# A change to a kernel

A Trainium2 kernel in Tile. Each change is traced through the code before it is run; then its result is given, and at the end why.

## The inputs

From the reference program:

~~~python
D_MODEL = 1024
BATCH = 1
SEQ = 256
DEPTH = 1
PLE_DIM = 256
EPS = 1e-6
SSD_HEADS = 16
SSD_HEAD_DIM = 64
SSD_INNER = SSD_HEADS * SSD_HEAD_DIM
SSD_GROUPS = 2
SSD_STATE = 64
SSD_CONV = 4
SSD_CHUNK = 128
SSD_CONV_CH = SSD_INNER + 2 * SSD_GROUPS * SSD_STATE
ATT_HEADS = 16
ATT_HEAD_DIM = 64
ATT_INNER = ATT_HEADS * ATT_HEAD_DIM
MOBA_BLOCK = 256
MOBA_TOPK = 3
MOBA_QCHUNK = 16
ROPE_THETA = 10000.0
IN_SPLITS = (SSD_INNER, SSD_CONV_CH, SSD_HEADS, ATT_INNER, ATT_INNER, ATT_INNER, D_MODEL, D_MODEL)
IN_WIDTH = 7440
N_GROUPS = 4
EXPERTS_PER_GROUP = 8
TOPK_IN_GROUP = 2
D_EXPERT = 256
CHUNK = 64
HEAD_SIZE = 64
D_RWKV = D_MODEL
N_RWKV_HEADS = D_RWKV // HEAD_SIZE
D_CONV = D_MODEL
CONV_WIDTH = 31
D_DECAY_LORA = 64
D_AAA_LORA = 64
D_GATE_LORA = 128
D_FF = 4 * D_MODEL
N_BRANCHES = 2
RMS_EPS = 1e-6
LN_EPS = 1e-5
GN_EPS = 64e-5
DECAY_OFFSET = 0.5
COL_RKV = 3 * D_RWKV
COL_GLU = 2 * D_CONV
COL_GATE = N_BRANCHES * D_MODEL
_drawn_inputs = setup_inputs
def setup_inputs(seed=0):
    out = dict(first_inputs(seed))
    for name, value in second_inputs(seed + 1).items():
        if name != "x":
            out[name + "_2"] = value
    return out
def setup_inputs(seed=0):
    import zlib
    import numpy as np
    out = dict(_drawn_inputs(seed))
    spreads = {}
    factors = {'b_router_group': 8.0,
     'b_router_expert': 3.037,
     'ple_norm_w': 5.988,
     'b_gate_2': 3.402,
     'aaa_a0_2': 4.016,
     'k_k_2': 47.617,
     'k_a_2': 3.591,
     'ln_x_g_2': 4.08,
     'ln_x_b_2': 8.0,
     'conv_b_2': 4.31,
     'conv_ln_g_2': 3.192,
     'conv_ln_b_2': 8.0,
     'norm_ff_g_2': 3.181}
    for name, (base, spread) in spreads.items():
        noise = np.random.default_rng([zlib.crc32(name.encode()), seed]).standard_normal(out[name].shape)
        drawn = base * np.exp(spread * noise) if base else spread * noise
        out[name] = __import__('jax').numpy.asarray(drawn.astype(out[name].dtype))
    for name, factor in factors.items():
        out[name] = (out[name] * factor).astype(out[name].dtype)
    return out
~~~

## The kernel

This version passes the check below. Parts that the changes do not touch are left out, as marked.

~~~python
from contextlib import ExitStack
import numpy as np
import concourse.bass as bass
import concourse.tile as tile
from concourse import mybir
from concourse._compat import with_exitstack
F32 = mybir.dt.float32
F32R = mybir.dt.float32r
BF = mybir.dt.bfloat16
I32 = mybir.dt.int32
AF = mybir.ActivationFunctionType
ALU = mybir.AluOpType
AX = mybir.AxisListType
T = 256
# ... lines 15 to 59 left out
        self.at = {}
        self.n = 0
    def add(self, name, width):
        self.at[name] = (self.n, width)
# ... lines 64 to 132 left out
class Net:
# ... lines 134 to 139 left out
        self.ps = ec(tc.tile_pool(name="ps", bufs=4, space=bass.MemoryType.PSUM))
        self.uid = 0
        self.rr = 0
    def pool(self, name, bufs=1, side="left"):
        return self.tc.tile_pool(name=name, bufs=bufs, side=side, reuse_waits="tile")
    def streams(self, name, raw, wsp):
        st = ExitStack()
        self.raw, self.wsp = (st.enter_context(self.pool(name + n, b)) for n, b in (("raw", raw), ("wsp", wsp)))
# ... lines 148 to 159 left out
    def a8(self, dt=F32, shape=(128, 8, 256), s="a"):
        return self.act.tile(list(shape), dt, name=self.name(s), tag="a8", bufs=self.na8)
    def t2(self, shape=(128, 512), dt=F32, s="t", bufs=6):
        return self.tmp.tile(list(shape), dt, name=self.name(s), tag="t2", bufs=bufs)
    def small(self, shape, dt=F32, s="s", bufs=8):
        n = int(np.prod(shape[1:]))
        assert n <= 64
        return self.tmp.tile(list(shape), dt, name=self.name(s), tag="sm", bufs=14)
    def bank(self, shape=(128, 512), tag="A", s="ps", dt=F32):
        return self.ps.tile(list(shape), dt, name=self.name(s), tag=tag, bufs=4)
    def P(self, name, j=0, n=1):
        o, w = self.off["p"][name]
        return self.par[:, o + j:o + j + n]
# ... lines 173 to 177 left out
    def fetch(self, src, shape=(128, 2, 512)):
        r = self.raw.tile(list(shape), F32, name=self.name("raw"), tag="raw")
        self.nc.sync.dma_start(r, src)
        return r
    def split(self, r):
        nc = self.nc
        hi = self.wsp.tile(list(r.shape), F32R, name=self.name("whi"), tag="whi")
        lo = self.wsp.tile(list(r.shape), F32R, name=self.name("wlo"), tag="wlo")
        nc.scalar.activation(hi, r, AF.Copy)
        nc.vector.tensor_sub(lo, r, hi.bitcast(F32))
        return hi, lo
# ... lines 189 to 191 left out
    def pin(self, on=True):
# ... lines 193 to 197 left out
    def feat(self, xh, xl, src, n=4, tag="A", pieces=None, pin=lambda i: None):
        nc = self.nc
        out = [self.bank((128, 256), tag) for _ in range(n)]
        for k0, kn, hi, lo in (self.pieces(src, 128 * n) if pieces is None else pieces):
            for f in range(n):
                c = slice(f * 128, f * 128 + 128)
                for k in range(kn):
                    kt = k0 + k
# ... lines 206 to 211 left out
        for k0, kn, hi, lo in self.pieces(src):
            self.tok_piece(out, xh, xl, k0, k0, kn, hi, lo, 7, pin)
        return out
    def tok_piece(self, out, xh, xl, x0, k0, kn, hi, lo, last, pin=lambda i: None):
        nc = self.nc
        for tt in range(2):
            s = slice(tt * 128, tt * 128 + 128)
            for k in range(kn):
                kt = k0 + k
# ... lines 221 to 224 left out
        V = self.nc.vector
        V.tensor_scalar(r.bitcast(I32), v.bitcast(I32), -0.5, 1597463007.0, op0=ALU.mult, op1=ALU.add)
        for _ in range(3):
# ... lines 228 to 240 left out
        self.rsqrt(ss, r, self.small(tuple(ss.shape), s="sd"))
# ... lines 242 to 253 left out
        V = nc.vector
# ... lines 255 to 257 left out
        V.tensor_scalar(k, f, float(np.log2(np.e)), MAGIC, op0=ALU.mult, op1=ALU.add)
        V.tensor_scalar(k, k, MAGIC, None, op0=ALU.subtract)
# ... lines 260 to 266 left out
        V.tensor_scalar(p, f, c[8], None, op0=ALU.mult)
# ... lines 268 to 270 left out
        V.tensor_scalar(e, k, 127.0, 8388608.0, op0=ALU.add, op1=ALU.mult)
        V.scalar_tensor_tensor(out, p, 1.0, e.bitcast(F32), op0=ALU.add, op1=ALU.mult)
    def diag(self, r, n=2):
        out = []
        for tt in range(n):
# ... lines 276 to 279 left out
    def transpose_chunk(self, X, c, xh, xl, wcol=None, dg=None):
        nc = self.nc
        for fp in range(2 * c, 2 * c + 2):
# ... lines 283 to 295 left out
            else:
                for f in range(2):
                    ft = 2 * fp + f
                    nc.scalar.activation(xh[:, ft, :], ps[:, f, :], AF.Copy, scale=self.P(wcol, ft))
                    nc.vector.scalar_tensor_tensor(xl[:, ft, :], ps[:, f, :], self.P(wcol, ft),
                                                   xh[:, ft, :].bitcast(F32), op0=ALU.mult, op1=ALU.subtract)
    def load_consts(self):
        nc, a = self.nc, self.a
        self.X = self.cst.tile([128, 2, 1024], F32, name="X", tag="xp")
        for tt in range(2):
# ... lines 306 to 310 left out
        self.ident = self.C("ident")
    def rope_tables(self):
# ... lines 313 to 316 left out
        nc.gpsimd.tensor_copy(self.identb, self.ident)
# ... lines 318 to 322 left out
        posf = self.t2((128, 256), s="posf")
        nc.vector.tensor_copy(posf, pos)
        ang = self.t2((128, 256), s="ang")
        nc.vector.tensor_scalar(ang, posf, self.C("invf"), None, op0=ALU.mult)
        k = self.t2((128, 256), s="k")
# ... lines 328 to 338 left out
        self.sinT = self.act.tile([128, 256], F32, name="sinT", tag="sinT")
        self.cosT = self.act.tile([128, 256], F32, name="cosT", tag="cosT")
        s = self.t2((128, 256), s="sn")
# ... lines 342 to 347 left out
    def conv4(self, ps, ft, out):
        nc = self.nc
        t = self.t2((128, 256), s="cv")
        nc.scalar.activation(t, ps, AF.Identity, scale=self.P("convw", 30 + ft), bias=self.P("convb", ft))
        for j in range(2, -1, -1):
            sh = 3 - j
            nc.vector.scalar_tensor_tensor(t[:, sh:], ps[:, :T - sh], self.P("convw", 10 * j + ft), t[:, sh:],
# ... lines 355 to 358 left out
        V = nc.vector
# ... lines 360 to 362 left out
        V.tensor_tensor(t, t, x, op=ALU.min)
        self.exp_small(u, t, shape)
        V.tensor_scalar(t, u, 2.0, None, op0=ALU.add)
# ... lines 366 to 374 left out
        V.scalar_tensor_tensor(acc, s, 2.0, acc, op0=ALU.mult, op1=ALU.mult)
        V.tensor_scalar(t, x, 0.0, None, op0=ALU.max)
        V.tensor_tensor(out, acc, t, op=ALU.add)
    def ssd(self, xh, xl):
        nc, a = self.nc, self.a
        V, PE, S = nc.vector, nc.tensor, nc.scalar
        xbc = self.a8(s="xbc")
# ... lines 382 to 385 left out
        def held(name):
            if name not in hold:
                hold[name] = self.a8(shape=(128, 2, 1024) if name == "xdt" else (128, 8, 256), s=name)
# ... lines 389 to 392 left out
        def steps():
# ... lines 394 to 396 left out
            dtT = self.t2((16, 256), s="dtT")
# ... lines 398 to 400 left out
            for tt in range(2):
                PE.transpose(ps[:, 16 * tt:16 * tt + 16], dtT[:, tt * 128:tt * 128 + 128], self.ident[:16, :16])
# ... lines 403 to 406 left out
            self.exp_small(A, self.P("alog", 0, 16), (128, 16))
# ... lines 408 to 427 left out
        def xdts(tt):
            xdt = held("xdt")
            for q in range(2):
                ps = self.bank((128, 512), "B")
                for f in range(4):
                    PE.transpose(ps[:, f * 128:f * 128 + 128], xbc[:, 4 * q + f, tt * 128:tt * 128 + 128], self.ident)
# ... lines 434 to 436 left out
        def heads(hp):
# ... lines 438 to 440 left out
            for j in range(2):
# ... lines 442 to 448 left out
                E = self.act.tile([128, 384], F32, name=self.name("E"), tag="E", bufs=3)
# ... lines 450 to 458 left out
            t = self.t2((128, 256), s="yt")
            V.scalar_tensor_tensor(t, xbc[:, hp, :], self.P("dskip", hp), py, op0=ALU.mult, op1=ALU.add)
            nc.gpsimd.tensor_mul(yg[:, hp, :], t, zs[:, hp, :])
        def norm():
            yg = held("zs")
            ps = self.bank((128, 2, 2), "B")
            for g in range(2):
                sq = [self.t2((128, 2, 256), s="sq") for _ in range(2)]
# ... lines 467 to 472 left out
            va, r, t = (self.small((128, 2, 2), s="va") for _ in range(3))
            V.tensor_scalar(va, ps, 1.0 / 512, 1e-6, op0=ALU.mult, op1=ALU.add)
            self.rsqrt(va, r, t)
            for g in range(2):
                ps = self.spread(r, g)
                for f in range(4):
                    ft = 4 * g + f
                    V.scalar_tensor_tensor(yg[:, ft, :], yg[:, ft, :], self.P("snw", ft), ps, op0=ALU.mult, op1=ALU.mult)
        return {"X": project, "T": steps, "Z": gate, "W": decay, "D": xdts, "Y": heads, "N": norm}, held
    def split_act(self, y, yh, yl, eng=None):
        for f in range(0, 8, 4):
            s = slice(f, f + 4)
            self.nc.scalar.activation(yh[:, s, :], y[:, s, :], AF.Copy)
            (eng or self.nc.gpsimd).tensor_sub(yl[:, s, :], y[:, s, :], yh[:, s, :].bitcast(F32))
    def rope(self, src):
        nc = self.nc
        sw = self.a8(s="sw")
# ... lines 490 to 501 left out
    def attention(self, xh, xl):
        nc, a = self.nc, self.a
        V, PE, S = nc.vector, nc.tensor, nc.scalar
        scale = 0.125
        hold = {}
        def held(name):
            if name not in hold:
                hold[name] = self.a8(F32R if name in ("ah", "al") else F32,
                                     (128, 2, 1024) if name == "v" else (128, 8, 256), s=name)
            return hold[name]
        def project(i, name):
            def f(c):
                raw = held(name)
                for f, ps in enumerate(self.feat(xh, xl, a["w_qkv"][2 * i + c])):
                    S.activation(raw[:, 4 * c + f, :], ps, AF.Copy)
# ... lines 517 to 519 left out
        def values(c):
            v = held("v")
            for tt, ps in enumerate(self.toks(xh, xl, a["w_qkv"][4 + c])):
                S.activation(v[:, tt, 512 * c:512 * c + 512], ps, AF.Copy)
        def heads(hp):
            q, k, v, yh, yl = (held(n) for n in ("q", "k", "v", "ah", "al"))
            ps = [self.bank((128, 384), "B") for _ in range(2)]
# ... lines 527 to 538 left out
            P = self.act.tile([128, 1024], F32, name=self.name("P"), tag="P", bufs=2)[:, 0:768].rearrange(
                "p (j t) -> p j t", j=2)
            for j in range(2):
                S.activation(P[:, j, 0:128], ps[j][:, 0:128], AF.Exp, scale=scale, bias=m[:, j:j + 1],
                             accum_out=z[:, j:j + 1])
                S.activation(P[:, j, 128:384], ps[j][:, 128:384], AF.Exp, scale=scale, bias=m[:, 2 + j:3 + j],
# ... lines 545 to 547 left out
            for j in range(2):
                V.tensor_scalar(P[:, j, 0:128], P[:, j, 0:128], z[:, j:j + 1], None, op0=ALU.mult)
                V.tensor_scalar(P[:, j, 128:384], P[:, j, 128:384], z[:, 2 + j:3 + j], None, op0=ALU.mult)
                pt = self.bank((128, 384), "B")
                for b in range(3):
                    PE.transpose(pt[:, b * 128:b * 128 + 128], P[:, j, b * 128:b * 128 + 128], self.ident)
                Pt = self.act.tile([128, 384], F32, name=self.name("Pt"), tag="E", bufs=3)
                V.tensor_copy(Pt, pt)
# ... lines 556 to 559 left out
            S.activation(yh[:, hp, :], py, AF.Copy)
            V.tensor_sub(yl[:, hp, :], py, yh[:, hp, :].bitcast(F32))
        return {"q": project(0, "q"), "k": project(1, "k"), "R": turn, "v": values, "A": heads}, held
    def branch(self, M, c, first, yh, yl, wg, wy, xh, xl):
# ... lines 564 to 566 left out
        for ps in self.toks(xh, xl, wg[c]):
            g = self.t2(s="g")
            nc.scalar.activation(g, ps, AF.Sigmoid)
            gs.append(g)
        for tt, ps in enumerate(self.toks(yh, yl, wy[c])):
# ... lines 572 to 576 left out
    def mix1(self):
        nc, a = self.nc, self.a
        V, S = nc.vector, nc.scalar
        X = self.X
        ss = self.small((128, 2), s="ss")
        for tt in range(2):
            self.square_sum(X[:, tt, :], ss[:, tt:tt + 1], dve=bool(tt))
        dg = self.diag(self.rstd_of(ss))
        xh, xl = self.a8(F32R, s="xh"), self.a8(F32R, s="xl")
# ... lines 586 to 593 left out
        parts["P"] = self.expert_early
        self.wi, self.early = 0, []
        M = None
        for tok in PROG1.split():
            op, arg = tok[0], [int(n) for n in tok[1:]]
            if op == "S":
                sh, sl = self.a8(F32R, s="sh"), self.a8(F32R, s="sl")
                self.split_act(ssd("zs"), sh, sl)
            elif op == "B":
                M = M or self.a8(shape=(128, 2, 1024), s="M")
                self.branch(M, arg[0], True, sh, sl, a["w_g"], a["w_sso"], xh, xl)
            elif op == "C":
                self.branch(M, arg[0], False, att("ah"), att("al"), a["w_g"][2:], a["w_ato"], xh, xl)
# ... lines 607 to 615 stand in the diff
        self.hT = [self.mw.tile([128, 4, 256], F32, name=f"hT{c}", tag="mw") for c in range(2)]
        self.wr = self.c1.tile([128, 8, 36], F32, name="wr")
        nc.gpsimd.dma_start(self.wr, a["w_r"])
        for c in range(2):
            s = slice(512 * c, 512 * c + 512)
            xr = []
            for tt in range(2):
                t = self.t2(s="xr")
                nc.gpsimd.dma_start(t, a["x"][:, tt, s])
                xr.append(t)
            for tt, ps in enumerate(self.toks(mh, ml, a["w_o"][c])):
                V.tensor_add(X1[:, tt, s], ps, xr[tt])
                self.square_sum(X1[:, tt, s], self.ss1[:, tt, c:c + 1])
            self.hT_chunk(X1, c)
        self.X1 = X1
        self.tap("X1", X1)
    def hT_chunk(self, X, c):
        nc = self.nc
        for fp in range(2 * c, 2 * c + 2):
            ps = self.bank((128, 2, 256), "B")
            for f in range(2):
                ft = 2 * fp + f
                for tt in range(2):
                    nc.tensor.transpose(ps[:, f, tt * 128:tt * 128 + 128], X[:, tt, ft * 128:ft * 128 + 128],
                                        self.ident)
            for f in range(2):
                ft = 2 * fp + f
                if f:
                    nc.vector.tensor_scalar(self.hT[c][:, ft % 4, :], ps[:, f, :], self.P("mnw", ft), None, op0=ALU.mult)
                else:
                    nc.scalar.activation(self.hT[c][:, ft % 4, :], ps[:, f, :], AF.Copy, scale=self.P("mnw", ft))
    def first_max(self, v, shape, m, name):
        nc = self.nc
        V = nc.vector
        V.tensor_reduce(m, v, axis=AX.X, op=ALU.max)
# ... lines 651 to 654 left out
        for _ in shape[1:-1]:
# ... lines 656 to 658 left out
        V.tensor_tensor(eq, v, bc(m), op=ALU.is_equal)
        V.scalar_tensor_tensor(eq, eq, -64.0, io, op0=ALU.mult, op1=ALU.add)
        V.tensor_reduce(ix, eq, axis=AX.X, op=ALU.min)
        V.tensor_tensor(oh, eq, bc(ix), op=ALU.is_equal)
        return oh
    def route(self, hT, r):
        nc, a = self.nc, self.a
        V, PE, S = nc.vector, nc.tensor, nc.scalar
        wr = self.wr
        ps = self.bank((128, 2, 36), "B")
        for tt in range(2):
            for kt in range(8):
                PE.matmul(ps[:, tt, :], hT[kt // 4][:, kt % 4, tt * 128:tt * 128 + 128], wr[:, kt, :], start=(kt == 0),
                          stop=(kt == 7))
        L = self.c1.tile([128, 2, 36], F32, name="L")
        for tt in range(2):
            V.scalar_tensor_tensor(L[:, tt, :], ps[:, tt, :], r[:, tt:tt + 1], self.P("rbias", 0, 36), op0=ALU.mult,
# ... lines 676 to 686 left out
        V.scalar_tensor_tensor(e2, o1, NEG, el, op0=ALU.mult, op1=ALU.add)
# ... lines 688 to 695 left out
        V.tensor_tensor(ge, gl, gm.unsqueeze(2).to_broadcast(list(g4)), op=ALU.subtract)
        S.activation(ge, ge, AF.Exp)
        V.tensor_reduce(gs, ge, axis=AX.X, op=ALU.add)
# ... lines 699 to 703 left out
        V.tensor_scalar(w1, w2, 1.0, None, op0=ALU.add)
# ... lines 705 to 710 left out
        V.tensor_tensor(o1, o1, b8(w1), op=ALU.mult)
        V.tensor_tensor(o2, o2, b8(w2), op=ALU.mult)
# ... lines 713 to 716 left out
        ps = self.bank((128, 3, 32), "B")
# ... lines 718 to 727 left out
    def overflow(self, acc, comb, rank, cnti):
        nc, a, tc = self.nc, self.a, self.tc
        V, PE, S = nc.vector, nc.tensor, nc.scalar
        cv = nc.values_load(cnti[0:1, 0:1], min_val=0, max_val=256)
        with tc.If(cv > 32):
            wo = [self.c1.tile([128, 2, 36], F32, name=f"wo{i}") for i in range(2)]
            V.memset(wo[0], 0.0)
            V.scalar_tensor_tensor(wo[0][:, :, 0:32], rank, 32.0, comb[:, :, 0:32], op0=ALU.is_gt, op1=ALU.mult)
# ... lines 736 to 750 stand in the diff
                            nc.gpsimd.dma_start(wd[kt][h], a["w_dn"][bass.ds(q, 1), kt, h, e // 2, :, e % 2, :].rearrange(
                                "o p n -> (o p) n"))
                    for tt in range(2):
                        g = self.act.tile([128, 384], F32, name=self.name("go"), tag="E", bufs=3)
                        S.activation(g[:, 0:256], gu[tt][:, 0:256], AF.Silu, scale=comb[:, tt, 32:33])
                        V.scalar_tensor_tensor(g[:, 0:256], g[:, 0:256], wo[0][:, tt, e:e + 1], gu[tt][:, 256:512],
                                               op0=ALU.mult, op1=ALU.mult)
                        for f in range(2):
                            PE.transpose(pt[:, f * 128:f * 128 + 128], g[:, f * 128:f * 128 + 128], self.ident)
                        gT = self.act.tile([128, 384], F32, name=self.name("gT"), tag="E", bufs=3)
                        V.tensor_copy(gT[:, 0:256], pt)
                        for h in range(2):
                            for kt in range(2):
                                PE.matmul(acc[tt][h], gT[:, kt * 128:kt * 128 + 128], wd[kt][h], start=False, stop=False,
# ... lines 765 to 767 left out
    def expert_fetch(self):
        a, n = self.a, self.wi
# ... lines 770 to 772 left out
        if tag != "a8":
            w = pool().tile([128, 2, 512], F32, name=self.name("we"), tag=tag)
        elif self.half is None:
            self.half = self.a8(shape=(128, 4, 512), s="we")
# ... lines 777 to 780 left out
        self.wi += 1
        self.early.append(w)
    def expert_early(self, *n):
        for _ in range(int("".join(map(str, n)))):
            self.expert_fetch()
    def expert_piece(self):
        if not self.early:
            self.expert_fetch()
        return self.early.pop(0)
    def moe(self):
# ... lines 791 to 797 stand in the diff
        comb, rank, cnti = self.route(self.hT, r)
        wsl, rsl = (self.c1.tile([128, 8], F32, name=n) for n in ("wsl", "rsl"))
        acc = [[self.bank(tag="A", s="acc") for _ in range(2)] for _ in range(2)]
        for h in range(2):
            for tt in range(2):
                PE.matmul(acc[tt][h], self.ident, X1[:, tt, 512 * h:512 * h + 512], start=True, stop=False,
                          skip_group_check=True)
        io = self.C("iota")[:, None, :].to_broadcast([128, 4, 32])
        def gather(q):
# ... lines 807 to 811 left out
            xg = self.act.tile([128, 8, 128], F32, name=self.name("xg"), tag="P", bufs=2)
            for f4 in range(2):
                ps = self.bank((128, 4, 128), "B")
                for f in range(4):
                    ft = 4 * f4 + f
                    for tt in range(2):
                        PE.matmul(ps[:, f, :], X1[:, tt, ft * 128:ft * 128 + 128], Pm[:, tt, :], start=(tt == 0),
                                  stop=(tt == 1))
                V.tensor_mul(xg[:, 4 * f4:4 * f4 + 4, :], ps,
                             self.P("mnw", 4 * f4, 4).unsqueeze(2).to_broadcast([128, 4, 128]))
            return Pm, xg
        def slots(q, Pm):
# ... lines 824 to 826 left out
            for tt in range(2):
                PE.transpose(ps[:, 64 + 128 * tt:192 + 128 * tt], Pm[:, tt, :], self.ident)
            wm = self.small((128, 32), s="wm")
            V.tensor_mul(wm, ps[:, 0:32], self.C("smask")[:, 32 * q:32 * q + 32])
            V.tensor_copy(rsl[:, q:q + 1], ps[:, 32:33])
            V.tensor_reduce(wsl[:, q:q + 1], wm, axis=AX.X, op=ALU.add)
            V.tensor_mul(wsl[:, q:q + 1], wsl[:, q:q + 1], rsl[:, q:q + 1])
            PT = self.act.tile([128, 256], F32R, name=self.name("PT"), tag=("pos", "row")[q % 2])
# ... lines 835 to 840 stand in the diff
                PT = slots(q, Pm)
            gu = self.bank(tag="B")
            for kt in range(8):
                w = [self.expert_piece() for i in range(2)]
                for e in range(4):
                    PE.matmul(gu[32 * e:32 * e + 32, :], xg[:, kt, 32 * e:32 * e + 32], w[e // 2][:, e % 2, :],
                              start=(kt == 0), stop=(kt == 7), skip_group_check=True)
# ... lines 848 to 852 left out
            g = self.act.tile([128, 384], F32, name=self.name("ge"), tag="E", bufs=3)
            S.activation(g[:, 0:256], gu[:, 0:256], AF.Silu, scale=rsl[:, q:q + 1])
            V.scalar_tensor_tensor(g[:, 0:256], g[:, 0:256], wsl[:, q:q + 1], gu[:, 256:512], op0=ALU.mult,
                                   op1=ALU.mult)
            pt = self.bank((128, 256), "B")
            for f in range(2):
                PE.transpose(pt[:, f * 128:f * 128 + 128], g[:, f * 128:f * 128 + 128], self.ident)
            gT = self.act.tile([128, 384], F32, name=self.name("gT"), tag="E", bufs=3)
            V.tensor_copy(gT[:, 0:256], pt)
            py = [self.bank(tag="B") for _ in range(2)]
            for kt in range(2):
                for h in range(2):
                    w = [self.expert_piece() for i in range(2)]
                    for e in range(4):
                        PE.matmul(py[h][32 * e:32 * e + 32, :], gT[:, kt * 128 + 32 * e:kt * 128 + 32 * e + 32],
                                  w[e // 2][:, e % 2, :], start=(kt == 0), stop=(kt == 1), skip_group_check=True)
            for h in range(2):
                yh, yl = (self.t2(dt=F32R, s="y") for _ in range(2))
                S.activation(yh, py[h], AF.Copy)
                V.tensor_sub(yl, py[h], yh.bitcast(F32))
                for tt in range(2):
                    for n, y in enumerate((yh, yl)):
# ... lines 875 to 882 stand in the diff
                V.tensor_copy(x, acc[tt][h])
# ... lines 884 to 898 stand in the diff
                n = 0
                for kt in range(2):
                    for x, ww in ((ph, hi), (pl, hi), (ph, lo)):
                        PE.matmul(ps, x[:, kt, ts], ww[:, kt, :], start=(n == 0), stop=(n == 5))
                        n += 1
                S.activation(U[:, tt, 512 * c:512 * c + 512], ps, AF.Copy)
    def ple(self):
        nc, a = self.nc, self.a
        V, PE, S = nc.vector, nc.tensor, nc.scalar
        X2 = self.X2
        xh, xl = self.a8(F32R, s="xh"), self.a8(F32R, s="xl")
        for c in range(2):
            self.transpose_chunk(X2, c, xh, xl, "plw")
# ... lines 912 to 918 stand in the diff
        sa = self.small((128, 2, 2, 2), s="sa")
        for c in range(2):
            s = slice(512 * c, 512 * c + 512)
            for tt, ps in enumerate(self.toks(xh, xl, a["w_pg"][c])):
                g = self.t2(s="g")
                S.activation(g, ps, AF.Sigmoid, scale=r[:, tt:tt + 1])
                V.tensor_mul(g, g, self.U[:, tt, s])
# ... lines 926 to 930 left out
        V.tensor_reduce(sb, sa, axis=AX.X, op=ALU.add)
        V.tensor_scalar(sb, sb, 1.0 / D, None, op0=ALU.mult)
        v1, v2 = sb[:, 0, :], sb[:, 1, :]
        V.tensor_scalar(v1, v1, 1e-6, None, op0=ALU.add)
        V.scalar_tensor_tensor(v2, v1, 1e-6, v2, op0=ALU.mult, op1=ALU.add)
        r12, r1, t = (self.small((128, 2), s="r12") for _ in range(3))
# ... lines 937 to 940 left out
        self.rsqrt(v1, r1, t)
        for tt in range(2):
# ... lines 943 to 945 left out
    def a4(self, dt=F32, shape=(128, 4, 256), s="b"):
        return self.sub.tile(list(shape), dt, name=self.name(s), tag="a4", bufs=self.na4)
    def loras(self, xh, xl):
        nc, a = self.nc, self.a
        V, PE, S, G = nc.vector, nc.tensor, nc.scalar, nc.gpsimd
        def pieces():
            for h in range(4):
                src = self.fetch(a["w_l1"][h], (128, 2, 256))
                r = self.raw.tile([128, 2, 512], F32, name=self.name("wl"), tag="raw")
                for o, i0, n, j in ((128, 0, 64, 0), (192, 64, 64, 1), (384, 128, 128, 2)):
                    V.tensor_mul(r[:, :, o:o + n], src[:, :, i0:i0 + n],
                                 self.P("mul", 8 * j + 2 * h, 2).unsqueeze(2).to_broadcast([128, 2, n]))
                for o in (0, 256):
                    V.tensor_sub(r[:, :, o:o + 128], src[:, :, o // 2:o // 2 + 128], r[:, :, o + 128:o + 256])
                yield (2 * h, 2) + self.split(r)
        ps = self.feat(xh, xl, None, pieces=pieces())
        out = []
        for f in range(2):
            t = self.cst.tile([128, 256], F32, name=f"lo{f}")
            S.activation(t, ps[2 * f], AF.Copy)
            V.tensor_add(t[:, 1:], ps[2 * f + 1][:, 0:255], t[:, 1:])
            out.append(t)
# ... lines 968 to 970 left out
    def a2(self, dt=F32, shape=(128, 2, 256), s="c"):
        return self.sub.tile(list(shape), dt, name=self.name(s), tag="a2", bufs=10)
    def rkv(self, xh, xl, i, hf, pin=lambda i: None):
        nc = self.nc
        out = [self.a2(s="rkv") for _ in range(2)]
        for f, ps in enumerate(self.feat(xh, xl, self.a["w_rkv"][2 * i + hf], pin=pin)):
            j = 8 * i + 4 * hf + f
            o = out[f // 2][:, f % 2, :]
            nc.scalar.activation(o, ps, AF.Copy, scale=self.omu[:, j:j + 1])
            nc.vector.scalar_tensor_tensor(o[:, 1:], ps[:, 0:255], self.P("mur", j), o[:, 1:],
                                           op0=ALU.mult, op1=ALU.add)
        return out
    def wkv_prep(self, hf, r, k, G):
        nc = self.nc
        V, PE, S = nc.vector, nc.tensor, nc.scalar
# ... lines 986 to 988 left out
        AR = self.sub.tile([128, 4, 4, 2, 64], F32, name=self.name("AR"), tag="AR", bufs=2)
        BK = self.sub.tile([128, 4, 4, 2, 64], F32, name=self.name("BK"), tag="BK", bufs=2)
        fac = self.sub.tile([128, 4, 4], F32, name=self.name("fac"), tag="fac", bufs=2)
        sq = [self.t2((128, 2, 256), s="sq") for _ in range(2)]
        for f in range(4):
            S.activation(sq[f // 2][:, f % 2, :], k[f // 2][:, f % 2, :], AF.Square, scale=self.P("kk", f0 + f))
        iv = self.inv_root(self.head_sums(sq), 1.0, None, 1e-24)
        cf = lambda t: t.rearrange("p f (c t) -> p f c t", t=64)
        for fp in range(2):
            sw, av, cu = (self.t2((128, 2, 256), s=n) for n in ("sw", "av", "cu"))
            for f in range(2):
                ft = f0 + 2 * fp + f
                c = slice((ft - f0) * 128, (ft - f0) * 128 + 128)
                for o, r0, b in ((sw, 0, "w0"), (av, 64, "a0")):
                    ps = self.bank((128, 256), "B")
                    PE.matmul(ps, w2[r0:r0 + 64, c], lw[r0:r0 + 64, :], start=True, stop=True)
                    S.activation(o[:, f, :], ps, AF.Sigmoid, bias=self.P(b, ft))
# ... lines 1006 to 1016 left out
            E = self.t2((128, 2, 256), s="E1")
# ... lines 1018 to 1021 left out
            kn = self.t2((128, 2, 256), s="kn")
            for f, ps in enumerate(self.head_spread(iv, (2 * fp, 2 * fp + 1))):
                V.scalar_tensor_tensor(kn[:, f, :], kp[:, f, :], self.P("kk", f0 + 2 * fp + f), ps, op0=ALU.mult,
                                       op1=ALU.mult)
            for f in range(2):
# ... lines 1027 to 1033 left out
                S.activation(av[:, f, :], av[:, f, :], AF.Identity, scale=self.P("ka", f0 + fl),
# ... lines 1035 to 1040 left out
    def inv_root(self, ps, mul, add, floor):
        nc = self.nc
        iv = self.sub.tile([128, 256], F32, name=self.name("iv"), tag="iv", bufs=1)
        vt = self.t2((128, 2, 256), s="vt")
# ... lines 1045 to 1051 left out
    def spread(self, r, c, tag="B"):
        ps = self.bank((128, 256), tag)
        for tt in range(2):
            self.nc.tensor.matmul(ps[:, 128 * tt:128 * tt + 128], r[:, tt, c:c + 1].to_broadcast([128, 128]), self.ident,
# ... lines 1056 to 1063 left out
    def head_spread(self, iv, fs):
        out = [self.bank((128, 256), "B") for _ in fs]
        for ps, f in zip(out, fs):
# ... lines 1067 to 1074 left out
    def blocks(self, hf, AR, BK):
        nc = self.nc
        V, PE, S, G = nc.vector, nc.tensor, nc.scalar, nc.gpsimd
# ... lines 1078 to 1080 left out
        for c in range(4):
            ps = [self.bank((128, 4, 128), "B") for _ in range(2)]
# ... lines 1083 to 1087 left out
        sy, W = (self.sub.tile([128, 16, 16], F32, name=self.name(n), tag=n, bufs=1) for n in ("sy", "W"))
# ... lines 1089 to 1093 left out
        E.memset(W, 0.0)
        E.memset(W.rearrange("p a b -> p (a b)")[:, 0:256:17], 1.0)
        for t in range(15):
            n, m = t + 1, 15 - t
            pr = self.t2((128, n, m), s="pr")
            E.tensor_tensor(pr, W[:, 0:n, t].unsqueeze(2).to_broadcast([128, n, m]),
                            sy[:, t, n:16][:, None, :].to_broadcast([128, n, m]), op=ALU.mult)
            E.tensor_tensor(W[:, 0:n, n:16], W[:, 0:n, n:16], pr, op=ALU.add)
        nc.sync.dma_start(self.diagonal(d2), W)
# ... lines 1103 to 1105 left out
    def wkv(self, hf, AR, BK, v, fac, GG):
        nc = self.nc
        V, PE, S, G = nc.vector, nc.tensor, nc.scalar, nc.gpsimd
        H = lambda h: slice(64 * h, 64 * h + 64)
        Gs = [GG[:, :, c] for c in range(4)]
        w4 = lambda tag, s: self.sub.tile([128, 4, 64], F32, name=self.name(s), tag=tag,
                                          bufs=4 if tag == "T3" else 1 if tag == "R" else 2)
        def merges(cs):
# ... lines 1114 to 1119 left out
            def quads(lhs, rhs):
                ps = self.bank((128, 4, 64), "B")
                for q in range(4):
                    for h in range(2):
                        r = self.ident[H(h), H(h)] if rhs is None else rhs[H(h), q, :]
                        PE.matmul(ps[H(h), q, :], lhs[H(h), q, :], r, start=True, stop=True)
                return ps
            for c in cs:
                S.activation(T0[c], quads(T0T[c], None), AF.Copy)
            for c in cs:
                S.activation(X[c], quads(LT[c], T0[c]), AF.Copy)
# ... lines 1131 to 1133 left out
            for c in cs:
# ... lines 1135 to 1139 left out
                for o in (0, 64):
                    S.activation(X[c][o + 32:o + 64, :, 0:32], ps[o + 32:o + 64], AF.Copy)
            for c in cs:
# ... lines 1143 to 1147 left out
                for o in (0, 64):
                    S.activation(T1T[c][o:o + 32, :, 32:64], ps[o:o + 32], AF.Copy)
            return [T1T[c] for c in cs]
        def pre(c):
            uv = self.sub.tile([128, 4, 2, 64], F32, name=self.name("uv"), tag="uv", bufs=2)
            ps = self.bank((128, 4, 64), "B")
            for q in range(4):
                for h in range(2):
                    PE.matmul(ps[H(1 - h), q, :], v[q // 2][H(h), q % 2, 64 * c:64 * c + 64], self.ident[H(h), H(h)],
                              start=True, stop=True)
            for h in range(2):
                S.activation(uv[H(1 - h), :, h, :], ps[H(1 - h)], AF.Copy)
            bt = self.sub.tile([128, 4, 2, 64], F32, name=self.name("bt"), tag="bt", bufs=2)
            for h in range(2):
                ps = self.bank((128, 4, 64), "B")
                for q in range(4):
                    PE.transpose(ps[:, q, :], BK[H(h), q, c, :, :].rearrange("p a t -> p (a t)"),
                                 self.ident[H(h), H(h)])
                S.activation(bt[:, :, h, :], ps, AF.Copy)
# ... lines 1167 to 1172 left out
            S.activation(nv, ps, AF.Copy)
            return uv, bt, nv
        def step(c, St, T, uv, bt, nv):
            if c == 0:
                R = nv
            else:
# ... lines 1179 to 1182 left out
                R = w4("R", "R")
                V.tensor_add(R, ps, nv)
            ps = self.bank((128, 4, 64), "B")
            for q in range(4):
                for h in range(2):
                    PE.matmul(ps[H(h), q, :], T[H(h), q, :], R[H(h), q, :], start=True, stop=True)
            S.activation(uv[H(0), :, 0, :], ps[H(0)], AF.Copy)
            S.activation(uv[H(1), :, 1, :], ps[H(1)], AF.Copy)
# ... lines 1191 to 1213 left out
            S.activation(self.y[:, 4 * hf:4 * hf + 4, 64 * c:64 * c + 64], po, AF.Copy)
            return Sn
        St = None
        T, R = [], []
        for part in STEPS.split(","):
            for w in part.split():
                if w[0] == "m":
                    T += merges([int(c) for c in w[1:]])
                elif w[0] == "p":
                    R.append(pre(int(w[1])))
                else:
                    c = int(w[1])
                    St = step(c, St, T[c], *R[c])
            yield
    def wkv_post(self, hf, rk, v, y):
        nc = self.nc
        V, PE, S, G = nc.vector, nc.tensor, nc.scalar, nc.gpsimd
        f0 = 4 * hf
        sq = [self.t2((128, 2, 256), s="sq") for _ in range(2)]
        for f in range(4):
# ... lines 1234 to 1237 left out
            S.activation(o, ps, AF.Copy)
        iv = self.inv_root(self.head_sums(sq), 1.0 / 64, 64e-5, None)
        for f in range(4):
# ... lines 1241 to 1244 left out
            t = self.t2((128, 256), s="gn")
            V.tensor_mul(t, y[:, ft, :], ps)
            S.activation(t, t, AF.Identity, scale=self.P("lxg", ft), bias=self.P("lxb", ft))
            br = self.t2((128, 128), s="br")
            G.tensor_scalar(br, self.C("bones"), self.P("rk", ft), 1.0, op0=ALU.mult, op1=ALU.mult)
            pb = self.bank((128, 256), "B")
            PE.matmul(pb, br, rk[f // 2][:, f % 2, :], start=True, stop=True)
            b = self.t2((128, 256), s="bo")
# ... lines 1253 to 1257 left out
    def conv_tile(self, up, ft, pin):
        nc = self.nc
        x = up[:, ft, :]
        o = self.keep.tile([128, 256], F32, name=self.name("cv"), tag="cv", bufs=5)
        nc.scalar.activation(o, x[:, 0:256], AF.Identity, scale=self.P("cw", ft), bias=self.P("cb", ft))
        for j in range(1, 31):
            last = x[:, 30:286] if j == 30 else o
            pin(nc.vector.scalar_tensor_tensor(last, x[:, j:j + 256], self.P("cw", 8 * j + ft), o, op0=ALU.mult,
                                               op1=ALU.add))
    def conformer(self, up, pin):
        nc = self.nc
        V, PE, S, G = nc.vector, nc.tensor, nc.scalar, nc.gpsimd
        cv = lambda n: self.keep.tile([128, 256], F32, name=self.name(n), tag="cv", bufs=5)
# ... lines 1271 to 1285 left out
        for ft in range(8):
            o = up[:, ft, 30:286]
            V.tensor_mul(o, o, rs)
            S.activation(o, o, AF.Silu, scale=self.P("clg", ft), bias=self.P("clb", ft))
    def mix2(self, late):
        nc, a = self.nc, self.a
        V, PE, S, G = nc.vector, nc.tensor, nc.scalar, nc.gpsimd
# ... lines 1293 to 1299 left out
        x4 = late.enter_context(self.pool("x4", 1, side="right"))
# ... lines 1301 to 1303 left out
    def branches(self, xh, xl, y, up):
        nc, a = self.nc, self.a
        V, G = nc.vector, nc.gpsimd
# ... lines 1307 to 1309 left out
        G.tensor_scalar(self.omu, self.P("mur", 0, 24), -1.0, 1.0, op0=ALU.mult, op1=ALU.add)
        self.oka = self.cst.tile([128, 8], F32, name="oka")
        G.tensor_scalar(self.oka, self.P("ka", 0, 8), -1.0, 1.0, op0=ALU.mult, op1=ALU.add)
# ... lines 1313 to 1319 left out
        k0, k1, gates, st = {}, {}, {}, [{}, {}]
        for tok in PROG.split():
# ... lines 1322 to 1326 left out
            elif op == "K":
                k0[n] = self.rkv(xh, xl, n, 0, pin)
            elif op == "R":
                k1[n] = self.rkv(xh, xl, n, 1, pin)
            elif op == "U":
# ... lines 1332 to 1340 left out
            else:
                d = st[n]
                if op == "A":
# ... lines 1344 to 1347 left out
                    r, k, d["v"] = ((k0, k1)[n][i] for i in range(3))
# ... lines 1349 to 1363 left out
    def gate(self, xh, xl, c, pin):
        gt = self.keep.tile([128, 4, 256], F32, name=self.name("gt"), tag="gt", bufs=4)
        for f, ps in enumerate(self.feat(xh, xl, self.a["w_g2"][c], pin=pin)):
            self.nc.scalar.activation(gt[:, f, :], ps, AF.Sigmoid, bias=self.P("bg2", 4 * c + f))
        return gt
    def glu(self, xh, xl, up, c, pin):
        nc, a = self.nc, self.a
        V, S, G = nc.vector, nc.scalar, nc.gpsimd
        sg = self.keep.tile([128, 4, 256], F32, name=self.name("sg"), tag="gt", bufs=4)
        for f, ps in enumerate(self.feat(xh, xl, a["w_glu"][2 + c], pin=pin)):
            S.activation(sg[:, f, :], ps, AF.Sigmoid)
        for f, ps in enumerate(self.feat(xh, xl, a["w_glu"][c])):
            V.tensor_mul(up[:, 4 * c + f, 30:286], ps, sg[:, f, :])
    def gated(self, gt, z, w, pin):
        nc = self.nc
        out = [self.bank((128, 256), "A") for _ in range(4)]
        for p in range(4):
# ... lines 1381 to 1383 left out
            for f in range(4):
                for k in range(2):
                    kt = 2 * p + k
                    pin(nc.tensor.matmul(out[f], r[:, k, 128 * f:128 * f + 128], z[:, kt, :], start=(kt == 0),
                                         stop=(kt == 7)))
        for f in range(4):
            nc.vector.tensor_mul(gt[:, f, :], out[f], gt[:, f, :])
    def merge2(self, y, gates, post):
        nc, a = self.nc, self.a
        V, S, G = nc.vector, nc.scalar, nc.gpsimd
        yh, yl, mh, ml = (post.tile([128, 8, 256], F32R, name=n) for n in ("yh", "yl", "mh2", "ml2"))
        self.split_act(y, yh, yl, V)
        for c in range(2):
            for f, ps in enumerate(self.feat(yh, yl, a["w_rwp"][c])):
                m = self.t2((128, 256), s="m")
                V.tensor_mul(m, ps, gates[c][:, f])
                V.tensor_add(m, m, gates[2 + c][:, f])
                S.activation(mh[:, 4 * c + f, :], m, AF.Copy)
# ... lines 1402 to 1404 left out
        for c in range(2):
            s = slice(512 * c, 512 * c + 512)
            xr = []
            for tt in range(2):
                t = self.t2(s="xr")
                G.dma_start(t, self.xs[:, tt, s])
                xr.append(t)
# ... lines 1412 to 1416 left out
    def ffn(self):
        nc, a = self.nc, self.a
        V, PE, S, G = nc.vector, nc.tensor, nc.scalar, nc.gpsimd
# ... lines 1420 to 1422 left out
        V.tensor_reduce(rf, self.ssf, axis=AX.X, op=ALU.add)
        V.tensor_scalar(rf, rf, 1.0 / D, 1e-6, op0=ALU.mult, op1=ALU.add)
        V.reciprocal(rf, rf)
        acc = [[self.bank(tag="A", s="acc") for _ in range(2)] for _ in range(2)]
        def hidden(c):
            fh, fl = self.a4(F32R, s="fh"), self.a4(F32R, s="fl")
            for f, ps in enumerate(self.feat(xh, xl, a["w_ff1"][c], tag="B")):
                t = self.t2((128, 256), s="re")
                S.activation(t, ps, AF.Relu)
                V.tensor_mul(t, t, t)
                S.activation(fh[:, f, :], t, AF.Copy)
# ... lines 1434 to 1436 left out
        for c in range(8):
# ... lines 1438 to 1440 left out
            for h in range(2):
                for p in range(2):
                    hi, lo = self.split(self.fetch(a["w_ff2"][c, h, p]))
                    self.tok_piece([acc[0][h], acc[1][h]], fh, fl, 2 * p, 4 * c + 2 * p, 2, hi, lo, 31)
# ... lines 1445 to 1447 left out
        for tt in range(2):
# ... lines 1449 to 1454 left out
        V.tensor_reduce(s2, so, axis=AX.X, op=ALU.add)
        r = self.rstd_of(s2)
        xw = self.t2(s="xw")
        G.tensor_mul(xw, XC[:, 0, 0:512], wrow[:, 0:512])
        for tt in range(2):
            for h in range(2):
                s = slice(512 * h, 512 * h + 512)
                if tt + h:
                    V.scalar_tensor_tensor(XC[:, tt, s], XC[:, tt, s], r[:, tt:tt + 1], wrow[:, s], op0=ALU.mult,
                                           op1=ALU.mult)
# ... lines 1465 to 1478 stand in the diff
            n.ring = [(mw, "mw")] * NEARLY + [(None, "a8")] * 16 + [(raw, "raw")] * 4
            n.ring += [(wsp, "whi"), (wsp, "wlo")] * 3 + [(mw, "mw")] * 2
            n.half = None
            with n.work("p1", 8):
                n.load_consts()
                n.mix1()
                n.moe()
    late = ctx.enter_context(ExitStack())
    with n.streams("s2", 3, 3):
        with n.pool("keep") as n.keep:
# ... lines 1489 to 1494 stand in the diff
    return n
def kernel(**inputs):
    import concourse.bacc as _bacc
    from concourse.bass_utils import run_bass_kernel_spmd as _run
    arrays, off = pack(inputs)
    nc = _bacc.Bacc("TRN2", target_bir_lowering=False, num_devices=1, dynamic_dma_scratch_size=4096)
# ... lines 1501 to 1503 left out
    a["out"] = nc.dram_tensor("out_0", (T, D), F32, kind="ExternalOutput").ap()
# ... lines 1505 to 1507 left out
    return r.results[0]["out_0"].reshape(1, T, D)
~~~

## The check

Each version is built for the chip and then run in the instruction-level simulator with its race detector on. The run must end, and the outputs must be finite and agree with the reference within bounds. A version can fail by a data race, a semaphore race, a deadlock, NaN or inf, wrong values, a read of memory that it has not written, or a refusal by the build. The simulator fills memory that was never written with NaN and refuses most reads of bytes that still belong to an earlier tile. Tile gives a tile its slot at its first write; tiles of one tag take their slots in the order in which the code first writes them, while other ready work may be reordered; a deadlock over slots is found when the kernel is built. The race detector takes semaphore waits and drains, with what follows from them, as order. Queue order serves between TensorE's matmuls and transposes, except in the row-tile case below; on another engine it does not order a compute instruction's write after an earlier compute instruction's read, whatever the distance. It also counts as data races, when nothing orders them, two engines on one PSUM bank and 32-partition quadrant, reads included; two matmuls from different row tiles of one tiling mode into one bank and quadrant; and two Pool instructions in which different Q7 cores both read or both write the same 16 partitions, the cores being counted from each operand's start partition. A wait on an engine's compute instruction covers its earlier compute instructions. Most reads of SBUF or PSUM bytes last written under another tensor's name are refused, padding included.

## Change 1, to the kernel above

~~~diff
--- before.py
+++ after.py
@@ -607,9 +607,9 @@
             else:
                 parts[op](*arg)
         mh, ml = self.a8(F32R, s="mh"), self.a8(F32R, s="ml")
-        self.expert_early(4)
         for c in range(2):
             self.transpose_chunk(M, c, mh, ml)
+        self.ple_load()
         self.expert_early(2)
         X1 = self.cst.tile([128, 2, 1024], F32, name="X1", tag="xp")
         self.ss1 = self.c1.tile([128, 2, 2], F32, name="ss1")
@@ -736,15 +736,20 @@
             for tt in range(2):
                 V.tensor_scalar(wo[0][:, tt, :], wo[0][:, tt, :], comb[:, tt, 32:33], None, op0=ALU.mult)
             V.memset(wo[1], 0.0)
-            hT = self.hT
+            X1 = self.X1
+            ht = self.bank((128, 256), "B")
             gu, pt = [self.bank(tag="B") for _ in range(2)], self.bank((128, 256), "B")
             with tc.For_i(0, 8) as q:
                 for e in range(4):
                     for kt in range(8):
                         w = self.t2(s="wf")
                         nc.gpsimd.dma_start(w, a["w_gu"][bass.ds(q, 1), kt, e // 2, :, e % 2, :].rearrange("o p n -> (o p) n"))
+                        hk = self.t2((128, 256), s="hk")
                         for tt in range(2):
-                            PE.matmul(gu[tt], hT[kt // 4][:, kt % 4, tt * 128:tt * 128 + 128], w, start=(kt == 0), stop=(kt == 7))
+                            PE.transpose(ht[:, tt * 128:tt * 128 + 128], X1[:, tt, kt * 128:kt * 128 + 128], self.ident)
+                        V.tensor_scalar(hk, ht, self.P("mnw", kt), None, op0=ALU.mult)
+                        for tt in range(2):
+                            PE.matmul(gu[tt], hk[:, tt * 128:tt * 128 + 128], w, start=(kt == 0), stop=(kt == 7))
                     wd = [[self.t2(s="wf") for _ in range(2)] for _ in range(2)]
                     for kt in range(2):
                         for h in range(2):
@@ -791,7 +796,7 @@
         nc, a = self.nc, self.a
         V, PE, S = nc.vector, nc.tensor, nc.scalar
         X1 = self.X1
-        self.expert_early(NFIRST - self.wi)
+        self.expert_early(NFIRST - 4 - self.wi)
         s2 = self.small((128, 2), s="s2")
         V.tensor_reduce(s2, self.ss1, axis=AX.X, op=ALU.add)
         r = self.rstd_of(s2)
@@ -835,6 +840,8 @@
             S.activation(PT, ps[:, 64:320], AF.Copy)
             return PT
         nxt = gather(0)
+        self.ple_proj()
+        self.expert_early(4)
         for q in range(8):
             Pm, xg = nxt
             if q:
@@ -875,8 +882,6 @@
                         PE.matmul(acc[tt][h], PT[:, tt * 128:tt * 128 + 128], y, start=False, stop=(q == 7 and n == 1),
                                   skip_group_check=True)
         self.ss2 = self.cst.tile([128, 2, 2], F32, name="ss2")
-        self.p = self.t2((128, 2, 256), s="p")
-        nc.sync.dma_start(self.p, a["pT"])
         for h in range(2):
             for tt in range(2):
                 x = X1[:, tt, 512 * h:512 * h + 512]
@@ -884,15 +889,27 @@
                 self.square_sum(x, self.ss2[:, tt, h:h + 1])
         self.X2 = X1
         self.tap("X2", X1)
+    def ple_load(self):
+        nc, a = self.nc, self.a
+        p = self.t2((128, 2, 256), s="p")
+        nc.sync.dma_start(p, a["pT"])
+        self.pp = self.act.tile([128, 2, 2, 256], F32R, name="pp", tag="P", bufs=2)
+        nc.scalar.activation(self.pp[:, 0], p, AF.Copy)
+        nc.vector.tensor_sub(self.pp[:, 1], p, self.pp[:, 0].bitcast(F32))
+        self.wp = []
+        for c in range(2):
+            r = self.fetch(a["w_ple"][c])
+            w = self.a8(F32R, (128, 2, 2, 512), s="wp")
+            nc.scalar.activation(w[:, 0], r, AF.Copy)
+            nc.vector.tensor_sub(w[:, 1], r, w[:, 0].bitcast(F32))
+            self.wp.append(w)
     def ple_proj(self):
         nc, a = self.nc, self.a
         V, PE, S = nc.vector, nc.tensor, nc.scalar
-        self.U = U = self.a8(shape=(128, 2, 1024), s="U")
-        ph, pl = (self.t2((128, 2, 256), F32R, s="ps") for _ in range(2))
-        S.activation(ph, self.p, AF.Copy)
-        V.tensor_sub(pl, self.p, ph.bitcast(F32))
+        U = self.U
+        ph, pl = self.pp[:, 0], self.pp[:, 1]
         for c in range(2):
-            hi, lo = self.split(self.fetch(a["w_ple"][c]))
+            hi, lo = self.wp[c][:, 0], self.wp[c][:, 1]
             for tt in range(2):
                 ts = slice(128 * tt, 128 * tt + 128)
                 ps = self.bank(tag="B")
@@ -912,7 +929,6 @@
         s2 = self.small((128, 2), s="s2")
         V.tensor_reduce(s2, self.ss2, axis=AX.X, op=ALU.add)
         r = self.rstd_of(s2)
-        self.ple_proj()
         wrow = self.act.tile([128, 1024], F32, name="wrow2", tag="row")
         nc.gpsimd.dma_start(wrow, a["rows"][0])
         xw = self.a8(shape=(128, 2, 1024), s="xw")
@@ -1465,14 +1481,16 @@
                 else:
                     S.activation(XC[:, tt, s], xw, AF.Copy, scale=r[:, tt:tt + 1])
                 nc.sync.dma_start(a["out"][128 * tt:128 * tt + 128, s], XC[:, tt, s])
-PROG1 = "X0 X1 T Z0 Z1 W D0 D1 Y5 Y6 Y0 Y1 Y2 v1 r Y3 Y4 Y7 N q0 q1 R0 k0 S k1 R1 v0 B1 A0 P12 A1 A2 B0 A3 A4 A5 A6 A7 P6 C0 C1"
+PROG1 = "X0 X1 T Z0 Z1 W D0 D1 Y5 Y6 Y0 Y1 Y2 v1 r Y3 Y4 Y7 N q0 q1 R0 k0 S k1 R1 v0 B1 A0 P10 A1 A2 B0 A3 A4 A5 A6 A7 P6 C0 C1"
 PROG = "K0 L K2 K1 A0 U0 B0 U1 M0 M0 M0 M0 M0 O0 R0 R1 R2 A1 G0 B1 G2 M1 M1 M1 M1 G1 G3 M1 C0 C1 C2 C3 C4 C5 C6 C7 O1 S D1 D0"
 STEPS = "m0 p0,m1 p1 s0,m2 p2 s1,m3 p3 s2,s3"
-NEARLY = 12
+NEARLY = 10
 NFIRST = 38
 @with_exitstack
 def net(ctx, tc, a, off, tap=None, upto=99):
     n = Net(ctx, tc, a, off, tap)
+    pu = ExitStack()
+    n.U = pu.enter_context(n.pool("pu", 1, side="right")).tile([128, 2, 1024], F32, name="U")
     with n.pool("mw", NEARLY + 2, side="right") as n.mw, n.pool("c1") as n.c1:
         with n.streams("s1", 4, 3):
             mw, raw, wsp = ((lambda p: lambda: p)(p) for p in (n.mw, n.raw, n.wsp))
@@ -1489,6 +1507,7 @@
             n.x2 = [n.keep.tile([128, 8, 256], F32R, name=m, tag=m) for m in ("xh2", "xl2")]
             with n.work("p3", 5):
                 n.ple()
+                pu.close()
             n.mix2(late)
         with n.work("p4", 1, 6):
             n.ffn()
~~~

### Trace

1. The diff, hunk by hunk.
   - mix1: the early fetch of 4 pieces goes. `ple_load()` comes after the two `transpose_chunk` calls (tags t2, P, raw, a8).
   - overflow: `hT` goes. There is a new bank `ht` (tag B) and new `hk` tiles (t2), with transposes of X1 and a VectorE scale.
   - moe start: `expert_early(NFIRST - 4 - self.wi)`.
   - moe: `ple_proj()` and `expert_early(4)` come after `gather(0)`.
   - moe end: the load of `self.p` is removed.
   - New `ple_load`. `ple_proj` reads `self.pp`, `self.wp` and `self.U`.
   - ple: the call to `ple_proj` is removed.
   - P12 becomes P10 and NEARLY becomes 10. Pool "pu" on the right holds U and is closed after `n.ple()`.

2. Ring length. Before: 12+16+4+6+2 = 40 entries, with 38 fetched early. After: 10+16+4+6+2 = 38, all fetched early. Pool mw has NEARLY+2 = 12 slots: 10 early pieces plus two `hT` tiles. Do entries 36 and 37 (mw) find slots? `hT` is last read by `route`, since overflow no longer reads it, and `expert_early(4)` is traced after that. Both find one.

3. Tag a8, 8 slots. P10 then P6 gives wi=16, with three a8 tiles. With M, mh and ml that makes 6, and the two `wp` tiles make 8. `expert_early(2)` takes M's slot after the transposes. In moe, 38-4-18 = 16 fetches follow: four a8 tiles, raw 4, whi/wlo 4. mh and ml free two slots; the last two a8 tiles wait for `wp`, whose last readers are in `ple_proj`, traced later. Is that a cycle? `ple_proj` needs `pp`, `wp`, U and a B bank, none of which comes from those two fetches. `gather(0)` does not need them either. Ready work may be scheduled past them, so this closes.

4. `ple_load` bytes. `p` is [128,2,256] F32, 2 KiB, which equals a t2 slot. `pp` is 2*2*256*4 = 4 KiB, equal to the P tile of 1024 F32. `wp` is 2*2*512*4 = 8 KiB, equal to an a8 tile. Both halves of each are written (`[:, 0]` by ScalarE, `[:, 1]` by VectorE) before `ple_proj` reads them. Tag P has 2 slots: `pp` and xg of `gather(0)`. `gather(1)` needs `pp` or the xg of `gather(0)` gone, and `ple_proj` comes first. No hole here.

5. U is 8 KiB in its own pool. mw loses 2*4 KiB. The sum is unchanged while both exist. U is written in `ple_proj` by `S.activation(U[:, tt, 512 * c...` for tt 0,1 and c 0,1, and read in ple by `V.tensor_mul(g, g, self.U[:, tt, s])`, all before `pu.close()`. On the right side mw was opened after pu and closes before it. The body of `work` is left out, so its side is not shown.

6. Values in overflow. `hk` = X1 transposed times mnw, the value `hT_chunk` makes. The norm factor still enters through `scale=comb[:, tt, 32:33]`. X1 is overwritten only at the end, by `V.tensor_copy(x, acc[tt][h])`. The operands are legal: VectorE reads one PSUM input and writes SBUF. The values agree.

7. PSUM banks in overflow. `bank` gives every tag `bufs=4`. Tags A and B take all 8 banks. The four `acc` tiles hold A for the whole of moe. Overflow now names `ht`, `gu[0]`, `gu[1]` and `pt`: four B tiles, where it had three. Is any other B tile live around the call?

8. Where the call stands. It takes `acc`, so it comes after `acc = [[...`. The printed and diffed lines of moe account for everything from there except 807-811 (start of `gather`), 824-826 (inside `slots`) and 848-852. The call line itself is left out. The loop prints `if q:` / `PT = slots(q, Pm)`, so q=0 must get its PT from 848-852; the next `gather` must stand there too. Those are five lines, and a one-time overflow call for q=0 fits with them. The gap lies between the last `PE.matmul(gu[32 * e:...` and `S.activation(g[:, 0:256], gu[:, 0:256], AF.Silu, ...)`. In that place moe's own `gu` (tag B) has been written and is still to be read.

9. Count at that place. Before: moe's `gu` + gu[0], gu[1], pt = 4 of 4. After: the same plus `ht` = 5 of 4. Can moe's `gu` be read before the If? The read is traced after the block and needs `rsl` of q=0, also written after it. The block is scheduled as a unit, and `rsl` of q=0 is copied from a `B` tile of `slots` that is first written after the block's `B` tiles; tiles of one tag take their slots in that order, so neither crosses it.

10. Can `ht` be released before `pt` is first written? First trip, e=0: `ht` is written at kt=0, then gu[0] and gu[1]. With moe's `gu` all four B slots are now taken. After kt=7 come g for tt=0 and then `PE.transpose(pt[...])`, which needs a fifth slot. `ht` is still used by e=1..3 of the same body.
    - Could those run ahead? Tag E is first written in order: g(tt0), gT(tt0), g(tt1). gT copies `pt`, so g(tt1) is held and gu[1] of e=0 is never read.
    - e=1, kt=0 cannot then write gu[1], so its `w` and `hk` stay live. With the four `wd` tiles of e=0 that fills the six t2 slots, and kt=1 gets none.
    - So `ht` is not finished, `pt` gets no slot, and nothing in the block frees one. This is a cycle over slots.

11. Remaining places. t2 inside the loop alone: four `wd` plus `w` and `hk` is 6 of 6, each in order, which would serve. In `ple_proj` the single B bank per (c, tt) is released by its ScalarE copy. The removed load of `self.p` has no reader left. With X1 in place of `hT`, the stationary operand is `hk`, guarded by the VectorE write that Tile orders. WAR on `ht` between kt steps is tracked as well.

12. Weighing. Data flow, shapes and SBUF totals hold. The finding is the fifth B bank in overflow; it is met when the block is scheduled, whether or not the branch would be taken. Its weak point is that the call line is left out, though the printed lines leave little other room. The forecast is a deadlock over PSUM slots found at build time.

Verdict before the run: it deadlocks (chance of passing: 24 in 100).

### Result

The version deadlocked.

~~~text
DeadlockException: Deadlock detected!
Tile Pm_731_3976 (needed by I-3977, InstTensorScalarPtr from kernel.py::814) is waiting for a slot of tag 'sinT' of pool 'p1' (bufs=1); all of that tag's slots are held by Pm_596_3336.
Tile Pm_764_4127 (needed by I-4128, InstTensorScalarPtr from kernel.py::814) is waiting for a slot of tag 'cosT' of pool 'p1' (bufs=1); all of that tag's slots are held by Pm_712_3861.
Tile we_773_4161 (needed by I-4162, InstDMACopy from kernel.py::785) is waiting for a slot of tag 'raw' of pool 's1raw' (bufs=4); all of that tag's slots are held by we_562_3207, we_563_3209, we_564_3211, we_565_3213.
Tile we_777_4177 (needed by I-4178, InstDMACopy from kernel.py::785) is waiting for a slot of tag 'whi' of pool 's1wsp' (bufs=3); all of that tag's slots are held by we_566_3215, we_568_3219, we_604_3392.
Tile we_778_4179 (needed by I-4180, InstDMACopy from kernel.py::785) is waiting for a slot of tag 'wlo' of pool 's1wsp' (bufs=3); all of that tag's slots are held by we_567_3217, we_569_3221, we_605_3394.
Tile ps_609_3455 (needed by I-3447, BassTileConditionalBlock from kernel.py::732) is waiting for a slot of tag 'B' of pool 'ps' (bufs=4); only 1 of that tag's slots is held (by ps_608_3400), but this control-flow block can't start until as many are free as its body uses.
Tile we_759_4092 (needed by I-4093, InstDMACopy from kernel.py::785) is waiting for a slot of tag 'a8' of pool 'p1' (bufs=8); all of that tag's slots are held by we_517_2990, we_558_3195, we_559_3198, we_560_3201, we_561_3204, we_756_4071, we_757_4078, we_758_4085.
Tile we_791_4230 (needed by I-4231, InstDMACopy from kernel.py::785) is waiting for a slot of tag 'mw' of pool 'mw' (bufs=12); all of that tag's slots are held by we_606_3396, we_607_3398, we_729_3968, we_730_3970, we_740_4010, we_741_4012, we_742_4018, we_743_4020, we_744_4026, we_745_4028, we_746_4034, we_747_4036.
[cut]
~~~

## Trying a fix

Step 9 found it. The refused block I-3447 needs four `B` slots, `ht` being the added one; `ps_608_3400`, likely moe's `gu`, holds one of `bufs=4`. It waits before starting, not mid-body as in step 10. Sharing `pt`'s bank with `ht` keeps the need at three.

~~~diff
--- before.py
+++ after.py
@@ -738,6 +738,6 @@
             V.memset(wo[1], 0.0)
             X1 = self.X1
-            ht = self.bank((128, 256), "B")
             gu, pt = [self.bank(tag="B") for _ in range(2)], self.bank((128, 256), "B")
+            ht = pt
             with tc.For_i(0, 8) as q:
                 for e in range(4):
~~~

The block's body uses three `B` banks, and with `gu` of moe the count is 4 of 4. Each use of the shared tile ends in a VectorE copy, to `hk` or `gT`, before the next transposes, and Tile orders that reuse. The sums stay in `gu[0]` and `gu[1]`, other banks. The risk is a later fault hidden so far, in the six t2 slots or around U's pool; it seems small. Chance of passing: 83 in 100.

The patched version passed the check.

The run confirms that three `B` banks in the body let the block start; the patched version was not run on a chip. That `ps_608_3400` is moe's `gu` rests on a left-out call line, as does the forecast's "4 of 4". The patch cures the fault for the check. It makes `ht`'s transposes and the uses of `pt` wait for each other; the rest of the change stays.

## Why change 1 failed

As the message puts it, this `tc.If` block can't start until as many `B` slots are free as its body uses; the counts come from the code. Before the change the body took three `B` banks, so one bank likely live across the block still fitted in `bufs=4`. The other waits listed are consequences of the block that cannot start: the patch changes none of their tags, and the version then passes.

On a chip. The build stops while the instructions are being ordered, so no program exists and nothing reaches a chip.

The trace in hindsight. Steps 7 to 9 decided it. Step 10 is false in its mechanism: "With moe's `gu` all four B slots are now taken" describes a block that has begun, while the message shows one B slot held and the block not started, so the t2 and tag E argument was not needed. Step 8 inferred the place of the call from left-out lines; the numbering of `ps_608` and `ps_609` supports it. Step 2's answer on the last two entries is borne out: `we_606` and `we_607` hold mw slots. The patched version's pass bears out steps 3 to 6 for the simulator, the `hk` path only as far as the test runs it.

To carry over. When a change adds a tile inside a `tc.If` body, add the slots of that tag that the body uses to those held across the block by tiles that the body does not use, and compare the sum with the tag's `bufs`, since by the message the block can't start until as many are free as its body uses.
